# A change to a kernel

A Trainium2 kernel in Tile for eight cores. Each change is traced through the code before it is run; then its result is given, and at the end why.

## The inputs

From the reference program:

~~~python
D_MODEL = 1024
BATCH = 1
SEQ = 2048
DEPTH = 1
CONV_WIDTH = D_MODEL
CONV_GROUPS = 8
CONV_KERNEL = 31
SGU_WIDTH = D_MODEL
SGU_HEADS = 8
SGU_HEAD_DIM = SGU_WIDTH // SGU_HEADS
CHUNK = 128
EPS = 1e-6
OFF_A_VAL = 0
OFF_A_GLU = OFF_A_VAL + CONV_WIDTH
OFF_A_SILU = OFF_A_GLU + CONV_WIDTH
OFF_B_U = OFF_A_SILU + CONV_WIDTH
OFF_B_V = OFF_B_U + SGU_WIDTH
OFF_B_SILU = OFF_B_V + SGU_WIDTH
OFF_G_A = OFF_B_SILU + SGU_WIDTH
OFF_G_B = OFF_G_A + D_MODEL
IN_COLS = OFF_G_B + D_MODEL
kernel_name = "hybrid_conformer_conv_gmlp_adaln"
_first_inputs = setup_float32
_narrow_inputs = setup_float32
~~~

The reference program's inputs, by name, type and shape, before any split over the cores:

~~~text
x: bfloat16 [1, 2048, 1024]
c: bfloat16 [1, 1024]
w_ada: bfloat16 [1, 1024, 3072]
b_ada: bfloat16 [1, 3072]
g_pre: bfloat16 [1, 1024]
w_in: bfloat16 [1, 1024, 8192]
conv_w: bfloat16 [1, 31, 1024]
conv_b: bfloat16 [1, 1024]
conv_ln_g: bfloat16 [1, 1024]
conv_ln_b: bfloat16 [1, 1024]
w_conv_out: bfloat16 [1, 1024, 1024]
sgu_ln_g: bfloat16 [1, 1024]
sgu_ln_b: bfloat16 [1, 1024]
w_sgu: bfloat16 [1, 8, 128, 128]
b_sgu: bfloat16 [1, 8, 128]
w_sgu_out: bfloat16 [1, 1024, 1024]
w_o: bfloat16 [1, 1024, 1024]
g_final: bfloat16 [1024]
~~~

## The kernel

This version passes the check below.

~~~python
import concourse.bass as bass
from concourse import mybir
from concourse.libnrt import PhysicalAddress, get_dma_mask_from_physical, logical_to_physical_core_id
from concourse.masks import make_identity
AF = mybir.ActivationFunctionType
ALU = mybir.AluOpType
BF = mybir.dt.bfloat16
F32 = mybir.dt.float32
I32 = mybir.dt.int32
P = 128
KO = 8
T = 256
H = 32
NT = T + H
AW = 290
RW = 284
EPS = 1e-6
GROUPS = [list(range(8))]
def input_shard_spec():
    c = ("core_a", "core_b", "hbm")
    return {"w_ada": (None, None, c), "b_ada": (None, c)}
def kernel(tc, ins, outs):
    nc = tc.nc
    out = outs[0][0]
    pid = nc.sync.partition_id()
    pidv = nc.vector.partition_id()
    SYNC = mybir.DependencyInfo(mybir.DependencyClass.Sync, mybir.DependencyReason.DATA)
    def rsqrt(pool, v, name):
        shp = list(v.shape)
        yi = pool.tile(shp, I32, name=name + "_y")
        t = pool.tile(shp, F32, name=name + "_t")
        nc.vector.tensor_scalar(yi[:], v[:].bitcast(I32), 1, None, ALU.logical_shift_right)
        nc.vector.tensor_scalar(yi[:], yi[:], -1.0, float(0x5F3759DF), ALU.mult, ALU.add)
        yf = yi[:].bitcast(F32)
        for it in range(3):
            nc.vector.tensor_mul(t[:], yf, yf)
            nc.vector.scalar_tensor_tensor(out=t[:], in0=t[:], scalar=-0.5, in1=v[:], op0=ALU.mult, op1=ALU.mult)
            o = v[:] if it == 2 else yf
            nc.vector.scalar_tensor_tensor(out=o, in0=t[:], scalar=1.5, in1=yf, op0=ALU.add, op1=ALU.mult)
    with (
        tc.sbuf_pool(name="const", bufs=1) as cp,
        tc.sbuf_pool(name="work", bufs=1) as wk,
        tc.sbuf_pool(name="w", bufs=12) as wp,
        tc.tile_pool(name="dr", bufs=1, space=bass.MemoryType.DRAM) as dp,
        tc.psum_pool(name="mm", bufs=6) as pp,
        tc.psum_pool(name="sm", bufs=2) as sp,
        tc.manual_schedule(engines={mybir.EngineType.PE}),
    ):
        def after(d, other, reason="order"):
            tc.add_manual_dep(d.ins, other.ins.name, SYNC, reason=reason)
            return d
        c8 = cp.tile([KO, P], BF, name="c8")
        nc.scalar.dma_start(out=c8[:], in_=ins["c"].rearrange("a (ko p) -> (a ko) p", p=P))
        wada = cp.tile([P, KO, 384], BF, name="wada")
        wav = ins["w_ada"][0].rearrange("(ko p) n -> p ko n", p=P)
        for ks in (slice(0, 3), slice(3, 8)):
            nc.sync.dma_start(out=wada[:, ks, :], in_=wav[:, ks, :])
        x = ins["x"][0]
        xh = cp.tile([H, 1024], BF, name="xh")
        xo = cp.tile([P, 2, 1024], BF, name="xo")
        for t in range(2):
            nc.sync.dma_start(out=xo[:, t, :], in_=x[bass.ds(pid * T + t * P, P), :])
        nc.sync.dma_start(out=xh[:], in_=x[bass.ds(((pid + 7) & 7) * T + (T - H), H), :])
        bada = cp.tile([1, 384], BF, name="bada")
        nc.scalar.dma_start(out=bada[:], in_=ins["b_ada"][:, :])
        GPRE, CB, CLG, CLB = range(4)
        rows = cp.tile([32, P], BF, name="rows")
        def load_row(eng, i, nm):
            eng.dma_start(out=rows[8 * i:8 * i + 8, :], in_=ins[nm].rearrange("a (ko p) -> (a ko) p", p=P))
        load_row(nc.scalar, GPRE, "g_pre")
        w_in = ins["w_in"][0].rearrange("(ko p) n -> p ko n", p=P)
        def load_w(src, c0, dep=None):
            t = wp.tile([P, KO, 256], BF, name="wchunk")
            d = nc.sync.dma_start(out=t[:], in_=src[:, :, c0:c0 + 256])
            if dep is not None:
                after(d, dep, "gather of mod first")
            return t
        with tc.manual_schedule(engines={mybir.EngineType.DVE, mybir.EngineType.Activation}):
            warm = cp.tile([P, 512], BF, name="warm")
            nc.vector.memset(warm[:], 0.0)
            epst = cp.tile([P, 1], F32, name="epst")
            nc.vector.memset(epst[:], EPS)
            tl = cp.tile([P, 1], F32, name="tl")
            nc.scalar.activation(tl[:], epst[:], AF.Sqrt)
            ident = cp.tile([P, P], BF, name="ident")
            make_identity(nc, ident[:])
            ms = cp.tile([P, 3], F32, name="ms")
            nc.vector.memset(ms[:], 1.0)
            onec = cp.tile([P, P], BF, name="onec")
            nc.vector.memset(onec[:], 1.0)
            mtab = cp.tile([P, 8], F32, name="mtab")
            nc.vector.memset(mtab[:], 1.0)
            nc.vector.memset(mtab[:, 0:1], 0.0)
            maskh = cp.tile([P, 1], F32, name="maskh")
            nc.vector.tensor_copy(maskh[:], mtab[:, bass.ds(pidv, 1)])
            identf = cp.tile([8, 8], F32, name="identf")
            nc.vector.tensor_copy(identf[:], ident[0:8, 0:8])
            tri = cp.tile([P, P], BF, name="tri")
            nc.gpsimd.affine_select(out=tri[:], in_=onec[:], compare_op=ALU.is_ge, fill=0.0, base=0,
                                    pattern=[[1, P]], channel_multiplier=-1)
            for i, nm in ((CB, "conv_b"), (CLG, "conv_ln_g"), (CLB, "conv_ln_b")):
                load_row(nc.gpsimd, i, nm)
            cw = wk.tile([P, 1024], BF, name="cw")
            nc.gpsimd.memset(cw[:], 0.0)
            for j in range(4):
                n = 8 if j < 3 else 7
                nc.gpsimd.dma_start(out=cw[32 * j:32 * j + n, :], in_=ins["conv_w"][0][j::4, :])
            wps = sp.tile([P, 512], F32, name="wps", tag="small")
            def keep_warm(n):
                for _ in range(n):
                    nc.tensor.matmul(wps[:], lhsT=warm[:, 0:P], rhs=warm[:], start=True, stop=True)
            keep_warm(6)
            cps_ = sp.tile([P, KO], BF, name="cps_", tag="small")
            nc.tensor.transpose(cps_[:], c8[:], ident[0:8, 0:8])
            cT = cp.tile([P, KO], BF, name="cT")
            nc.vector.tensor_copy(cT[:], cps_[:])
            mps = sp.tile([1, 384], F32, name="mps", tag="small")
            for ko in range(KO):
                nc.tensor.matmul(mps[:], lhsT=cT[:, ko:ko + 1], rhs=wada[:, ko, :],
                                 start=(ko == 0), stop=(ko == KO - 1))
            mrow = cp.tile([1, 384], F32, name="mrow")
            madd = nc.vector.tensor_add(mrow[:], mps[:], bada[:])
            gpp = sp.tile([P, KO], BF, name="gpp", tag="small")
            nc.tensor.transpose(gpp[:], rows[0:8, :], ident[0:8, 0:8])
            wps = sp.tile([P, 512], F32, name="wps", tag="small")
            keep_warm(10)
            j0 = wk.tile([P, 1024], BF, name="j0", tag="T8")
            nc.scalar.activation(j0[:], xo[:, 0, :], AF.Square, accum_out=ms[:, 0:1])
            j1 = wk.tile([P, 1024], BF, name="j1", tag="T3")
            nc.vector.scalar_tensor_tensor(out=j1[:], in0=xo[:, 1, :], scalar=1.0, in1=xo[:, 1, :],
                                           op0=ALU.mult, op1=ALU.mult, accum_out=ms[:, 1:2])
            gpre = cp.tile([P, KO], F32, name="gpre")
            nc.vector.tensor_copy(gpre[:], gpp[:])
            jh = wk.tile([H, 1024], BF, name="jh", tag="T9")
            nc.scalar.activation(jh[:], xh[:], AF.Square, accum_out=ms[0:H, 2:3])
            std = cp.tile([P, 3], F32, name="std")
            nc.scalar.activation(std[:], ms[:], AF.Sqrt, bias=epst[:], scale=1.0 / 1024.0)
            rstd = cp.tile([P, 3], F32, name="rstd")
            nc.vector.reciprocal(rstd[:], std[:])
            xn = wk.tile([P, 2, 1024], BF, name="xn", tag="T1")
            xhn = wk.tile([H, 1024], BF, name="xhn", tag="T4")
            for q in range(2):
                qs = slice(512 * q, 512 * q + 512)
                nc.vector.tensor_scalar(xn[:, 0, qs], xo[:, 0, qs], rstd[:, 0:1], None, ALU.mult)
                nc.scalar.activation(xn[:, 1, qs], xo[:, 1, qs], AF.Identity, scale=rstd[:, 1:2])
                nc.vector.tensor_scalar(xhn[:, qs], xh[:, qs], rstd[0:H, 2:3], None, ALU.mult)
            mall = cp.tile([8, 384], F32, name="mall")
            tp = [pp.tile([P, 3, NT], BF, name=f"tp{q}", tag="mm") for q in range(3)]
            tps = [tp[ko // 3][:, ko % 3, :] for ko in range(KO)]
            def x_transposes(kos):
                for ko in kos:
                    ks = slice(ko * P, (ko + 1) * P)
                    for t in range(2):
                        nc.tensor.transpose(tps[ko][:, H + t * P:H + (t + 1) * P], xn[:, t, ks], ident[:])
            x_transposes(range(KO))
            for ko in range(KO):
                nc.tensor.transpose(tps[ko][:, 0:H], xhn[:, ko * P:(ko + 1) * P], ident[0:H, 0:H])
        with tc.collective(replica_groups=GROUPS, shared_outs=[mall[:]], sems=1) as cc:
            (recv,) = cc.sems
            inc = cc.remote_dma_broadcast_einops(mall[:], mrow[:], remote_sem=recv, repeat="R p f -> S (R p) f")
            cc.wait_inc(recv, inc, acquire=[mall[:]])
        modp = sp.tile([P, 24], F32, name="modp", tag="small")
        for m in range(3):
            nc.tensor.transpose(modp[:, m::3], mall[:, m * P:(m + 1) * P], identf[:])
        keep_warm(1)
        shift = cp.tile([P, KO], F32, name="shift")
        nc.scalar.copy(shift[:], modp[:, 0:8])
        sc = cp.tile([P, KO], F32, name="sc")
        nc.vector.scalar_tensor_tensor(out=sc[:], in0=modp[:, 8:16], scalar=1.0, in1=gpre[:],
                                       op0=ALU.add, op1=ALU.mult)
        hT = cp.tile([P, KO, NT], BF, name="hT")
        for ko in range(KO):
            if ko not in (1, 3, 6):
                hlast = nc.vector.tensor_scalar(hT[:, ko, :], tps[ko], sc[:, ko:ko + 1], shift[:, ko:ko + 1],
                                                ALU.mult, ALU.add)
            else:
                nc.scalar.activation(hT[:, ko, :], tps[ko], AF.Identity, bias=shift[:, ko:ko + 1],
                                     scale=sc[:, ko:ko + 1])
        tg = cp.tile([P, 1], F32, name="tg")
        nc.scalar.activation(tg[:], hT[:, 6, 0:1], AF.Gelu)
        WT = wk.tile([P, 32, 32], BF, name="WT")
        after(nc.vector.transpose(WT[:].rearrange("p b m -> p (b m)"), cw[:]), hlast)
        E = cp.tile([P, 32], BF, name="E")
        after(nc.vector.tensor_add(E[:], ident[:, 0:32], ident[:, 32:64]), hlast)
        nc.vector.tensor_add(E[:], E[:], ident[:, 64:96])
        nc.vector.tensor_add(E[:], E[:], ident[:, 96:128])
        pair = {}
        for n in (64, 32):
            pair[n] = cp.tile([P, P], F32, name=f"pair{n}")
            for j in range(P // n):
                if n == 64:
                    after(nc.vector.tensor_add(pair[n][:, 64 * j:64 * j + 64], ident[:, 0:64], ident[:, 64:128]), hlast)
                else:
                    nc.vector.tensor_copy(pair[n][:, 32 * j:32 * j + 32], E[:])
        nc.vector.tensor_scalar(E[:], E[:], 0.5, None, ALU.mult)
        Rt = []
        tanhs = []
        for hf in range(2):
            a = wk.tile([P, 4, AW], BF, name="a", bufs=2)
            nc.gpsimd.memset(a[:, :, NT:AW], 0.0)
            for q in range(2):
                wg = load_w(w_in, 1024 + 512 * hf + 256 * q, madd if hf or q else None)
                wv = load_w(w_in, 512 * hf + 256 * q, madd)
                pss = [pp.tile([P, NT], F32, name=f"gv{k}", tag="mm") for k in range(4)]
                order = [(k, ko) for k in range(4) for ko in range(KO)]
                if not (hf or q):
                    order.sort(key=lambda o: (o[0] == 3, o[1], o[0]))
                for k, ko in order:
                    i, w = k // 2, (wg, wv)[k % 2]
                    nc.tensor.matmul(pss[k][:], lhsT=w[:, ko, i * P:(i + 1) * P], rhs=hT[:, ko, :],
                                     start=(ko == 0), stop=(ko == KO - 1))
                for i in range(2):
                    g = 2 * q + i
                    gp, vp = pss[2 * i:2 * i + 2]
                    th = wk.tile([P, NT], F32, name="th", bufs=2)
                    tanhs.append(nc.scalar.activation(th[:], gp[:], AF.Tanh, scale=0.5))
                    nc.vector.scalar_tensor_tensor(out=a[:, g, 0:NT], in0=th[:], scalar=1.0, in1=vp[:],
                                                   op0=ALU.add, op1=ALU.mult)
            nc.vector.tensor_scalar(a[:, :, 0:H], a[:, :, 0:H], maskh[:], None, ALU.mult)
            ad = dp.tile([512, AW], BF, name=f"ad{hf}")
            nc.gpsimd.dma_start(out=ad[:].rearrange("(g c) u -> c g u", c=P), in_=a[:])
            R = wk.tile([P, 16, RW], BF, name=f"R{hf}", tag=f"E{1 + hf}")
            for j in range(4):
                nc.gpsimd.dma_start(out=R[32 * j:32 * j + 32, :, :],
                                    in_=ad[:].rearrange("(b c) u -> c b u", c=32)[:, :, 2 + j:2 + j + RW])
            Rt.append(R)
        wsg = wk.tile([P, 8, P], BF, name="wsg")
        after(nc.gpsimd.dma_start(out=wsg[:], in_=ins["w_sgu"][0].rearrange("h t s -> t h s")), tanhs[1])
        bsr = wk.tile([1, 8, P], BF, name="bsr")
        after(nc.gpsimd.dma_start(out=bsr[:], in_=ins["b_sgu"][:, :, :]), tanhs[1])
        slg = wk.tile([P, 1024], BF, name="slg")
        slb = wk.tile([P, 1024], BF, name="slb")
        after(nc.gpsimd.dma_start(out=slg[:], in_=ins["sgu_ln_g"][0, :].partition_broadcast(P)), tanhs[1])
        after(nc.gpsimd.dma_start(out=slb[:], in_=ins["sgu_ln_b"][0, :].partition_broadcast(P)), tanhs[1])
        gfin = {}
        for n in (64, 32):
            gfin[n] = cp.tile([P, 8 * n], BF, name=f"gfin{n}")
            for j in range(P // n):
                after(nc.gpsimd.dma_start(out=gfin[n][n * j:n * j + n, :],
                                          in_=ins["g_final"][8 * n * j:8 * n * j + 8 * n].partition_broadcast(n)),
                      tanhs[7])
        vps = sp.tile([P, 32], BF, name="vps", tag="small")
        nc.tensor.transpose(vps[:], rows[:], ident[0:32, 0:32])
        vec = cp.tile([P, 4, KO], F32, name="vec")
        nc.vector.tensor_copy(vec[:].rearrange("p v k -> p (v k)"), vps[:])
        gv = wk.tile([P, 2, 1024], BF, name="gv", tag="T9")
        st = wk.tile([P, 2, 2, 6], F32, name="st")
        for hf in range(2):
            wv = [load_w(w_in, 4096 + 512 * hf + 256 * q) for q in range(2)]
            for t in range(2):
                vp = pp.tile([P, 512], F32, name="vp2", tag="mm")
                for q in range(2):
                    for ko in range(KO):
                        nc.tensor.matmul(vp[:, 256 * q:256 * q + 256], lhsT=hT[:, ko, H + t * P:H + (t + 1) * P],
                                         rhs=wv[q][:, ko, :], start=(ko == 0), stop=(ko == KO - 1))
                nc.scalar.activation(gv[:, t, 512 * hf:512 * (hf + 1)], vp[:], AF.Gelu)
                nc.vector.bn_stats(st[:, t, hf, :], gv[:, t, 512 * hf:512 * (hf + 1)])
        wsT = wk.tile([P, 8, P], BF, name="wsT")
        for hh in range(2):
            tp = sp.tile([P, 4, P], BF, name="wtp", tag="small")
            for i in range(4):
                nc.tensor.transpose(tp[:, i, :], wsg[:, hh * 4 + i, :], ident[:])
            nc.vector.tensor_mul(wsT[:, hh * 4:hh * 4 + 4, :], tp[:], tri[:].unsqueeze(1).broadcast_to([P, 4, P]))
        mv = wk.tile([P, 2, 2], F32, name="mv")
        vn = wk.tile([P, 2, 1024], BF, name="vn", tag="T7")
        for t in range(2):
            nc.vector.bn_aggr(mv[:, t, :], st[:, t, :, :].rearrange("p a b -> p (a b)"))
        rv = wk.tile([P, 2], F32, name="rv")
        nc.vector.tensor_scalar(rv[:], mv[:, :, 1], EPS, None, ALU.add)
        rsqrt(wk, rv, "rv")
        for t in range(2):
            nc.vector.tensor_scalar(vn[:, t, :], gv[:, t, :], mv[:, t, 0:1], rv[:, t:t + 1],
                                    ALU.subtract, ALU.mult)
            nc.vector.tensor_mul(vn[:, t, :], vn[:, t, :], slg[:])
            nc.vector.tensor_add(vn[:, t, :], vn[:, t, :], slb[:])
        def proj(c0, func, dst, scale=1.0, part=range(4)):
            for q in part:
                w = load_w(w_in, c0 + 256 * q)
                ps = pp.tile([P, 2, T], F32, name="ps", tag="mm")
                for i in range(2):
                    cs = slice(i * P, (i + 1) * P)
                    for ko in range(KO):
                        nc.tensor.matmul(ps[:, i, :], lhsT=w[:, ko, cs], rhs=hT[:, ko, H:NT],
                                         start=(ko == 0), stop=(ko == KO - 1))
                act = nc.scalar.activation(dst[:, 2 * q:2 * q + 2, :], ps[:], func, scale=scale)
            return act
        gu = wk.tile([P, KO, T], BF, name="gu", tag="T3")
        proj(3072, AF.Gelu, gu)
        mallb = cp.tile([8, 384], BF, name="mallb")
        nc.vector.tensor_copy(mallb[:], mall[:])
        gate = cp.tile([P, 1024], BF, name="gate")
        for hf in range(2):
            gp = pp.tile([P, 512], F32, name="gtp", tag="mm")
            for R_, c0, n, o in (((5, 128, 256, 0), (6, 0, 256, 256)), ((6, 256, 128, 0), (7, 0, 384, 128)))[hf]:
                nc.tensor.matmul(gp[:, o:o + n], lhsT=ident[0:8, R_:R_ + 1].broadcast_to([8, P]),
                                 rhs=mallb[:, c0:c0 + n], start=True, stop=True)
            nc.vector.tensor_scalar(gate[:, 512 * hf:512 * hf + 512], gp[:], 0.5, None, ALU.mult)
        sz = wk.tile([P, KO, T], BF, name="sz", tag="T4")
        proj(5120, AF.Silu, sz, part=(0, 1))
        sg = wk.tile([P, KO, T], BF, name="sg", tag="T5")
        YB = wk.tile([P, KO, T], BF, name="YB")
        for h in range(8):
            s_ps = pp.tile([P, 2, P], F32, name="sps", tag="mm")
            for t in range(2):
                nc.tensor.matmul(s_ps[:, t, :], lhsT=vn[:, t, h * P:(h + 1) * P], rhs=wsT[:, h, :],
                                 start=True, stop=False)
                nc.tensor.matmul(s_ps[:, t, :], lhsT=onec[0:1, :], rhs=bsr[0:1, h, :], start=False, stop=True)
            nc.vector.tensor_mul(sg[:, h, :], s_ps[:].rearrange("p a b -> p (a b)"), gu[:, h, :])
        proj(5120, AF.Silu, sz, part=(2, 3))
        for q in range(4):
            nc.vector.tensor_mul(YB[:, 2 * q:2 * q + 2, :], sg[:, 2 * q:2 * q + 2, :], sz[:, 2 * q:2 * q + 2, :])
        Wd = wk.tile([P, 32, 8, 32], BF, name="Wd", tag="E0")
        for q in range(16):
            bs = slice(2 * q, 2 * q + 2)
            eng = nc.gpsimd if q % 8 < 3 else nc.vector
            eng.tensor_tensor(Wd[:, bs, :, :], WT[:, bs, 0:8].unsqueeze(3).broadcast_to([P, 2, 8, 32]),
                              E[:].unsqueeze(1).unsqueeze(1).broadcast_to([P, 2, 8, 32]), ALU.mult)
        y = wk.tile([P, KO, T], BF, name="y", tag="T1")
        ysq = wk.tile([P, KO, T], BF, name="ysq", tag="T8")
        ydone = []
        for g in range(KO):
            cps = pp.tile([P, T], F32, name="cps", tag="mm")
            R = Rt[g // 4]
            for m in range(8):
                for i in range(4):
                    nc.tensor.matmul(cps[32 * i:32 * i + 32, :], lhsT=Wd[:, 4 * g + i, m, :],
                                     rhs=R[:, (4 * g + i) % 16, 4 * m:4 * m + T],
                                     start=(m == 0), stop=(m == 7), tile_position=(0, 32 * i))
            ydone.append(nc.vector.tensor_scalar(y[:, g, :], cps[:], vec[:, CB, g:g + 1], None, ALU.add))
            nc.scalar.activation(ysq[:, g, :], cps[:], AF.Square, bias=vec[:, CB, g:g + 1])
        wo = wk.tile([P, KO, 1024], BF, name="wo")
        wov = ins["w_o"][0].rearrange("(ko p) n -> p ko n", p=P)
        for j in range(4):
            after(nc.gpsimd.dma_start(out=wo[:, :, 256 * j:256 * j + 256], in_=wov[:, :, 256 * j:256 * j + 256]),
                  ydone[2 * j])
        for j in range(4):
            cs = slice(256 * j, 256 * j + 256)
            nc.gpsimd.tensor_tensor(wo[:, :, cs], wo[:, :, cs], gate[:, cs].unsqueeze(1).broadcast_to([P, KO, 256]),
                                    ALU.mult)
        sza = wk.tile([P, KO, T], BF, name="sza", tag="T4")
        proj(2048, AF.Silu, sza)
        stp = sp.tile([P, 2, 2], F32, name="stp", tag="small")
        for t in range(2):
            for k, src in enumerate((y, ysq)):
                for g in range(KO):
                    nc.tensor.matmul(stp[:, t, k:k + 1], lhsT=src[:, g, t * P:(t + 1) * P], rhs=onec[:, 0:1],
                                     start=(g == 0), stop=(g == KO - 1))
        sts = wk.tile([P, 2, 2], F32, name="sts")
        nc.vector.tensor_scalar(sts[:], stp[:], 1.0 / 1024.0, None, ALU.mult)
        var = wk.tile([P, 2], F32, name="var")
        nc.vector.tensor_mul(var[:], sts[:, :, 0], sts[:, :, 0])
        nc.vector.tensor_sub(var[:], sts[:, :, 1], var[:])
        nc.vector.tensor_scalar(var[:], var[:], 0.0, EPS, ALU.max, ALU.add)
        rsqrt(wk, var, "var")
        dg = wk.tile([P, 2, 2, P], BF, name="dg")
        for t in range(2):
            nc.vector.tensor_scalar(dg[:, 0, t, :], ident[:], sts[:, t, 0:1], None, ALU.mult)
            nc.vector.tensor_scalar(dg[:, 1, t, :], ident[:], var[:, t:t + 1], None, ALU.mult)
        sB = wk.tile([P, KO, T], BF, name="sB", tag="T5")
        sA = wk.tile([P, KO, T], BF, name="sA", tag="T3")
        proj(7168, AF.Tanh, sB, 0.5, (0, 1))
        bps = sp.tile([P, 2, T], F32, name="bps", tag="small")
        for k in range(2):
            nc.tensor.matmul(bps[:, k, :], lhsT=onec[:], rhs=dg[:, k, :, :].rearrange("p t c -> p (t c)"),
                             start=True, stop=True)
        proj(7168, AF.Tanh, sB, 0.5, (2, 3))
        bst = wk.tile([P, 2, T], BF, name="bst")
        nc.vector.tensor_copy(bst[:], bps[:])
        YA = wk.tile([P, KO, T], BF, name="YA", tag="T7")
        yc = wk.tile([P, KO, T], BF, name="yc", tag="T8")
        yd = wk.tile([P, KO, T], BF, name="yd", tag="T9")
        for q in range(4):
            gs = slice(2 * q, 2 * q + 2)
            nc.vector.tensor_sub(yc[:, gs, :], y[:, gs, :], bst[:, 0:1, :].broadcast_to([P, 2, T]))
            nc.vector.tensor_mul(yc[:, gs, :], yc[:, gs, :], bst[:, 1:2, :].broadcast_to([P, 2, T]))
            for g in (2 * q, 2 * q + 1):
                nc.scalar.activation(yd[:, g, :], yc[:, g, :], AF.Silu, bias=vec[:, CLB, g:g + 1],
                                     scale=vec[:, CLG, g:g + 1])
            nc.vector.tensor_mul(YA[:, gs, :], yd[:, gs, :], sza[:, gs, :])
        ga = proj(6144, AF.Tanh, sA, 0.5)
        after(nc.scalar.activation(tl[:], sA[:, 7, 0:1], AF.Sqrt, scale=0.0, bias=epst[:]), ga)
        wcv = ins["w_conv_out"][0].rearrange("(ko p) n -> p ko n", p=P)
        wsv = ins["w_sgu_out"][0].rearrange("(ko p) n -> p ko n", p=P)
        wsl = [load_w(wsv, 256 * q) for q in range(4)]
        wcl = [load_w(wcv, 256 * q) for q in range(4)]
        waves = [(0, 64), (64, 64), (128, 64), (192, 32), (224, 32)]
        mBs, mTs, fps, sss = {}, {}, {}, {}
        def out_proj(w, wl, Y, halves):
            r0, n = waves[w]
            for hf in range(halves):
                m = KO // halves
                ps = pp.tile([P, m, n], F32, name="ops", tag="mm")
                for i in range(m):
                    o = hf * m + i
                    for ko in range(KO):
                        nc.tensor.matmul(ps[:, i, :], lhsT=wl[o // 2][:, ko, (o % 2) * P:(o % 2) * P + P],
                                         rhs=Y[:, ko, r0:r0 + n], start=(ko == 0), stop=(ko == KO - 1))
                yield hf * m, m, ps
        def stage_B(w):
            r0, n = waves[w]
            mB = wk.tile([P, KO, n], BF, name=f"mB{n}", bufs=2)
            for o, m, ps in out_proj(w, wsl, YB, 1):
                nc.vector.scalar_tensor_tensor(out=mB[:], in0=sB[:, :, r0:r0 + n],
                                               scalar=1.0, in1=ps[:], op0=ALU.add, op1=ALU.mult)
            mBs[w] = mB
        def stage_A(w):
            r0, n = waves[w]
            mT = wk.tile([P, KO, n], BF, name=f"mT{n}", bufs=2)
            for o, m, ps in out_proj(w, wcl, YA, 2):
                mA = wk.tile([P, m, n], BF, name=f"mA{n}", bufs=2)
                nc.vector.scalar_tensor_tensor(out=mA[:], in0=sA[:, o:o + m, r0:r0 + n],
                                               scalar=1.0, in1=ps[:], op0=ALU.add, op1=ALU.mult)
                nc.vector.tensor_add(mT[:, o:o + m, :], mA[:], mBs[w][:, o:o + m, :])
            mTs[w] = mT
        def stage_O(w):
            r0, n = waves[w]
            t, ro0 = divmod(r0, P)
            c = 8 * n
            ps = pp.tile([P, c], F32, name="fps", tag="mm")
            for k in range(KO + 1):
                ko = KO if k == 0 else k - 1
                for j in range(P // n):
                    cs = slice(c * j, c * j + c)
                    lt = ident[:, ro0:ro0 + n] if ko == KO else mTs[w][:, ko, :]
                    rh = xo[:, t, cs] if ko == KO else wo[:, ko, cs]
                    nc.tensor.matmul(ps[n * j:n * j + n, :], lhsT=lt, rhs=rh, start=(k == 0),
                                     stop=(k == KO), tile_position=(0, n * j))
            jk = wk.tile([P, c], BF, name=f"jk{n}")
            ss = wk.tile([P, 1], F32, name="ss", bufs=2)
            nc.scalar.activation(jk[:], ps[:], AF.Square, accum_out=ss[:])
            fps[w], sss[w] = ps, ss
        def stage_P(w):
            r0, n = waves[w]
            c, J = 8 * n, P // n
            ro = wk.tile([P, c], BF, name=f"ro{w}")
            sps = sp.tile([P, 1], F32, name="sps2", tag="small")
            nc.tensor.matmul(sps[:], lhsT=pair[n][:], rhs=sss[w][:], start=True, stop=True)
            sd = wk.tile([P, 1], F32, name="sd", bufs=2)
            nc.scalar.activation(sd[:], sps[:], AF.Sqrt, bias=epst[:], scale=1.0 / 1024.0)
            nc.vector.reciprocal(sd[:], sd[:])
            nc.vector.scalar_tensor_tensor(out=ro[:], in0=fps[w][:], scalar=sd[:], in1=gfin[n][:],
                                           op0=ALU.mult, op1=ALU.mult)
            o_view = out.rearrange("(s r) (j c) -> j r s c", s=8, j=J)[:, r0:r0 + n]
            every = wk.tile([P, 8, c], BF, name=f"every{w}", tag=f"E{w}")
            with tc.collective(replica_groups=GROUPS, shared_outs=[every[:]], sems=1, stream=f"wave{w}") as cc:
                (recv,) = cc.sems
                for arm in tc.SwitchCoreId([mybir.EngineType.Pool, mybir.EngineType.SP], n=256):
                    rank = arm.logical % 8
                    phys = [logical_to_physical_core_id(arm.logical - rank + r, arm.node_id_4, trn_type="TRN2")
                            for r in range(8)]
                    if rank:
                        to = PhysicalAddress.from_phys(phys[0], node_id=arm.node_id_4)
                        cc.remote_dma(every[:, rank, :], ro[:], remote_sem=recv, pid=to.pnc,
                                      routing_id=to.rid,
                                      dma_engine_mask=get_dma_mask_from_physical(phys[rank], phys[0]))
                    else:
                        k = sum(bin(get_dma_mask_from_physical(phys[r], phys[0])).count("1") for r in range(1, 8))
                        for j in range(J):
                            nc.sync.dma_start(out=o_view[j, :, 0, :], in_=ro[n * j:n * j + n, :])
                        cc.wait_entry_barrier(synchronizes=[every[:]])
                        cc.wait_inc(recv, k, acquire=[every[:]])
                        for j in range(J):
                            eng = nc.sync if j % 2 else nc.gpsimd
                            eng.dma_start(out=o_view[j, :, 1:8, :], in_=every[n * j:n * j + n, 1:8, :])
        stage_B(0)
        stage_A(0)
        for w in range(1, len(waves)):
            stage_B(w)
            stage_O(w - 1)
            stage_A(w)
            stage_P(w - 1)
        stage_O(len(waves) - 1)
        stage_P(len(waves) - 1)
~~~

## The check

Each version is built for the chip and then run in the instruction-level simulator with its race detector on. The run must end, and the outputs must be finite and agree with the reference within bounds. A version can fail by a data race, a semaphore race, a deadlock, NaN or inf, wrong values, a read of memory that it has not written, or a refusal by the build. The simulator fills memory that was never written with NaN and refuses most reads of bytes that still belong to an earlier tile. Tile gives a tile its slot at its first write; tiles of one tag take their slots in the order in which the code first writes them, while other ready work may be reordered; a deadlock over slots is found when the kernel is built.

## Change 1, to the kernel above

~~~diff
--- before.py
+++ after.py
@@ -56,11 +56,12 @@
         for ks in (slice(0, 3), slice(3, 8)):
             nc.sync.dma_start(out=wada[:, ks, :], in_=wav[:, ks, :])
         x = ins["x"][0]
-        xh = cp.tile([H, 1024], BF, name="xh")
+        xh = cp.tile([P, 256], BF, name="xh")
         xo = cp.tile([P, 2, 1024], BF, name="xo")
         for t in range(2):
             nc.sync.dma_start(out=xo[:, t, :], in_=x[bass.ds(pid * T + t * P, P), :])
-        nc.sync.dma_start(out=xh[:], in_=x[bass.ds(((pid + 7) & 7) * T + (T - H), H), :])
+        xhv = x[bass.ds(((pid + 7) & 7) * T + (T - H), H), :].rearrange("r (q c) -> q r c", q=4)
+        nc.sync.dma_start(out=xh[:], in_=xhv)
         bada = cp.tile([1, 384], BF, name="bada")
         nc.scalar.dma_start(out=bada[:], in_=ins["b_ada"][:, :])
         GPRE, CB, CLG, CLB = range(4)
@@ -84,7 +85,7 @@
             nc.scalar.activation(tl[:], epst[:], AF.Sqrt)
             ident = cp.tile([P, P], BF, name="ident")
             make_identity(nc, ident[:])
-            ms = cp.tile([P, 3], F32, name="ms")
+            ms = cp.tile([P, 4], F32, name="ms")
             nc.vector.memset(ms[:], 1.0)
             onec = cp.tile([P, P], BF, name="onec")
             nc.vector.memset(onec[:], 1.0)
@@ -98,6 +99,13 @@
             tri = cp.tile([P, P], BF, name="tri")
             nc.gpsimd.affine_select(out=tri[:], in_=onec[:], compare_op=ALU.is_ge, fill=0.0, base=0,
                                     pattern=[[1, P]], channel_multiplier=-1)
+            E = cp.tile([P, 32], BF, name="E")
+            nc.vector.tensor_add(E[:], ident[:, 0:32], ident[:, 32:64])
+            nc.vector.tensor_add(E[:], E[:], ident[:, 64:96])
+            nc.vector.tensor_add(E[:], E[:], ident[:, 96:128])
+            pair = {n: cp.tile([P, P], F32, name=f"pair{n}") for n in (64, 32)}
+            nc.vector.tensor_copy(pair[32][:].rearrange("p (j r) -> p j r", r=32),
+                                  E[:].unsqueeze(1).broadcast_to([P, 4, 32]))
             for i, nm in ((CB, "conv_b"), (CLG, "conv_ln_g"), (CLB, "conv_ln_b")):
                 load_row(nc.gpsimd, i, nm)
             cw = wk.tile([P, 1024], BF, name="cw")
@@ -126,35 +134,41 @@
             keep_warm(10)
             j0 = wk.tile([P, 1024], BF, name="j0", tag="T8")
             nc.scalar.activation(j0[:], xo[:, 0, :], AF.Square, accum_out=ms[:, 0:1])
+            CU = 704
             j1 = wk.tile([P, 1024], BF, name="j1", tag="T3")
-            nc.vector.scalar_tensor_tensor(out=j1[:], in0=xo[:, 1, :], scalar=1.0, in1=xo[:, 1, :],
+            nc.vector.scalar_tensor_tensor(out=j1[:, 0:CU], in0=xo[:, 1, 0:CU], scalar=1.0, in1=xo[:, 1, 0:CU],
                                            op0=ALU.mult, op1=ALU.mult, accum_out=ms[:, 1:2])
-            gpre = cp.tile([P, KO], F32, name="gpre")
-            nc.vector.tensor_copy(gpre[:], gpp[:])
-            jh = wk.tile([H, 1024], BF, name="jh", tag="T9")
-            nc.scalar.activation(jh[:], xh[:], AF.Square, accum_out=ms[0:H, 2:3])
+            jh = wk.tile([P, 256], BF, name="jh", tag="T9")
+            nc.scalar.activation(jh[:], xh[:], AF.Square, accum_out=ms[:, 3:4])
+            nc.scalar.activation(j1[:, CU:1024], xo[:, 1, CU:1024], AF.Square, accum_out=ms[:, 2:3])
+            hps = sp.tile([P, 1], F32, name="hps", tag="small")
+            nc.tensor.matmul(hps[:], lhsT=pair[32][:], rhs=ms[:, 3:4], start=True, stop=True)
+            nc.vector.tensor_add(ms[:, 1:2], ms[:, 1:2], ms[:, 2:3])
+            nc.vector.tensor_copy(ms[:, 2:3], hps[:])
             std = cp.tile([P, 3], F32, name="std")
-            nc.scalar.activation(std[:], ms[:], AF.Sqrt, bias=epst[:], scale=1.0 / 1024.0)
+            nc.scalar.activation(std[:], ms[:, 0:3], AF.Sqrt, bias=epst[:], scale=1.0 / 1024.0)
             rstd = cp.tile([P, 3], F32, name="rstd")
             nc.vector.reciprocal(rstd[:], std[:])
             xn = wk.tile([P, 2, 1024], BF, name="xn", tag="T1")
-            xhn = wk.tile([H, 1024], BF, name="xhn", tag="T4")
-            for q in range(2):
-                qs = slice(512 * q, 512 * q + 512)
-                nc.vector.tensor_scalar(xn[:, 0, qs], xo[:, 0, qs], rstd[:, 0:1], None, ALU.mult)
-                nc.scalar.activation(xn[:, 1, qs], xo[:, 1, qs], AF.Identity, scale=rstd[:, 1:2])
-                nc.vector.tensor_scalar(xhn[:, qs], xh[:, qs], rstd[0:H, 2:3], None, ALU.mult)
+            xhn = wk.tile([P, 256], BF, name="xhn", tag="T4")
+            gpre = cp.tile([P, KO], F32, name="gpre")
+            nc.scalar.activation(xn[:, 1, 512:1024], xo[:, 1, 512:1024], AF.Identity, scale=rstd[:, 1:2])
+            nc.vector.tensor_scalar(xn[:, 0, 0:512], xo[:, 0, 0:512], rstd[:, 0:1], None, ALU.mult)
+            nc.vector.tensor_scalar(xn[:, 1, 0:512], xo[:, 1, 0:512], rstd[:, 1:2], None, ALU.mult)
+            nc.vector.tensor_scalar(xhn[:], xh[:], rstd[:, 2:3], None, ALU.mult)
+            nc.vector.tensor_scalar(xn[:, 0, 512:1024], xo[:, 0, 512:1024], rstd[:, 0:1], None, ALU.mult)
+            nc.vector.tensor_copy(gpre[:], gpp[:])
             mall = cp.tile([8, 384], F32, name="mall")
-            tp = [pp.tile([P, 3, NT], BF, name=f"tp{q}", tag="mm") for q in range(3)]
-            tps = [tp[ko // 3][:, ko % 3, :] for ko in range(KO)]
-            def x_transposes(kos):
-                for ko in kos:
-                    ks = slice(ko * P, (ko + 1) * P)
-                    for t in range(2):
-                        nc.tensor.transpose(tps[ko][:, H + t * P:H + (t + 1) * P], xn[:, t, ks], ident[:])
-            x_transposes(range(KO))
-            for ko in range(KO):
-                nc.tensor.transpose(tps[ko][:, 0:H], xhn[:, ko * P:(ko + 1) * P], ident[0:H, 0:H])
+            tp = [pp.tile([P, 4, T], BF, name=f"tp{q}", tag="mm") for q in range(2)]
+            tph = pp.tile([P, 2, P], BF, name="tph", tag="mm")
+            for q in range(4):
+                for t in range(2):
+                    nc.tensor.transpose(tp[0][:, q, t * P:(t + 1) * P], xn[:, t, q * P:(q + 1) * P], ident[:])
+            for b in range(2):
+                nc.tensor.transpose(tph[:, b, :], xhn[:, b * P:(b + 1) * P], ident[:])
+            for q in range(4, KO):
+                for t in range(2):
+                    nc.tensor.transpose(tp[1][:, q - 4, t * P:(t + 1) * P], xn[:, t, q * P:(q + 1) * P], ident[:])
         with tc.collective(replica_groups=GROUPS, shared_outs=[mall[:]], sems=1) as cc:
             (recv,) = cc.sems
             inc = cc.remote_dma_broadcast_einops(mall[:], mrow[:], remote_sem=recv, repeat="R p f -> S (R p) f")
@@ -169,30 +183,22 @@
         nc.vector.scalar_tensor_tensor(out=sc[:], in0=modp[:, 8:16], scalar=1.0, in1=gpre[:],
                                        op0=ALU.add, op1=ALU.mult)
         hT = cp.tile([P, KO, NT], BF, name="hT")
-        for ko in range(KO):
-            if ko not in (1, 3, 6):
-                hlast = nc.vector.tensor_scalar(hT[:, ko, :], tps[ko], sc[:, ko:ko + 1], shift[:, ko:ko + 1],
-                                                ALU.mult, ALU.add)
-            else:
-                nc.scalar.activation(hT[:, ko, :], tps[ko], AF.Identity, bias=shift[:, ko:ko + 1],
-                                     scale=sc[:, ko:ko + 1])
+        with tc.manual_schedule(engines={mybir.EngineType.DVE, mybir.EngineType.Activation}):
+            for ko in range(KO):
+                for dst, src in ((hT[:, ko, H:NT], tp[ko // 4][:, ko % 4, :]),
+                                 (hT[:, ko, 0:H], tph[:, ko % 2, 32 * (ko // 2):32 * (ko // 2) + 32])):
+                    if ko not in (1, 4, 6):
+                        hlast = nc.vector.tensor_scalar(dst, src, sc[:, ko:ko + 1], shift[:, ko:ko + 1],
+                                                        ALU.mult, ALU.add)
+                    else:
+                        nc.scalar.activation(dst, src, AF.Identity, bias=shift[:, ko:ko + 1], scale=sc[:, ko:ko + 1])
         tg = cp.tile([P, 1], F32, name="tg")
         nc.scalar.activation(tg[:], hT[:, 6, 0:1], AF.Gelu)
         WT = wk.tile([P, 32, 32], BF, name="WT")
         after(nc.vector.transpose(WT[:].rearrange("p b m -> p (b m)"), cw[:]), hlast)
-        E = cp.tile([P, 32], BF, name="E")
-        after(nc.vector.tensor_add(E[:], ident[:, 0:32], ident[:, 32:64]), hlast)
-        nc.vector.tensor_add(E[:], E[:], ident[:, 64:96])
-        nc.vector.tensor_add(E[:], E[:], ident[:, 96:128])
-        pair = {}
-        for n in (64, 32):
-            pair[n] = cp.tile([P, P], F32, name=f"pair{n}")
-            for j in range(P // n):
-                if n == 64:
-                    after(nc.vector.tensor_add(pair[n][:, 64 * j:64 * j + 64], ident[:, 0:64], ident[:, 64:128]), hlast)
-                else:
-                    nc.vector.tensor_copy(pair[n][:, 32 * j:32 * j + 32], E[:])
-        nc.vector.tensor_scalar(E[:], E[:], 0.5, None, ALU.mult)
+        after(nc.vector.tensor_scalar(E[:], E[:], 0.5, None, ALU.mult), hlast)
+        for j in range(2):
+            after(nc.vector.tensor_add(pair[64][:, 64 * j:64 * j + 64], ident[:, 0:64], ident[:, 64:128]), hlast)
         Rt = []
         tanhs = []
         for hf in range(2):
@@ -226,8 +232,9 @@
             Rt.append(R)
         wsg = wk.tile([P, 8, P], BF, name="wsg")
         after(nc.gpsimd.dma_start(out=wsg[:], in_=ins["w_sgu"][0].rearrange("h t s -> t h s")), tanhs[1])
-        bsr = wk.tile([1, 8, P], BF, name="bsr")
-        after(nc.gpsimd.dma_start(out=bsr[:], in_=ins["b_sgu"][:, :, :]), tanhs[1])
+        bsr = wk.tile([P, 8, P], BF, name="bsr")
+        after(nc.gpsimd.dma_start(out=bsr[:].rearrange("p h t -> p (h t)"),
+                                  in_=ins["b_sgu"][0].rearrange("h t -> (h t)").partition_broadcast(P)), tanhs[1])
         slg = wk.tile([P, 1024], BF, name="slg")
         slb = wk.tile([P, 1024], BF, name="slb")
         after(nc.gpsimd.dma_start(out=slg[:], in_=ins["sgu_ln_g"][0, :].partition_broadcast(P)), tanhs[1])
@@ -303,9 +310,10 @@
             s_ps = pp.tile([P, 2, P], F32, name="sps", tag="mm")
             for t in range(2):
                 nc.tensor.matmul(s_ps[:, t, :], lhsT=vn[:, t, h * P:(h + 1) * P], rhs=wsT[:, h, :],
-                                 start=True, stop=False)
-                nc.tensor.matmul(s_ps[:, t, :], lhsT=onec[0:1, :], rhs=bsr[0:1, h, :], start=False, stop=True)
-            nc.vector.tensor_mul(sg[:, h, :], s_ps[:].rearrange("p a b -> p (a b)"), gu[:, h, :])
+                                 start=True, stop=True)
+            nc.vector.tensor_add(sg[:, h, :].rearrange("p (a b) -> p a b", a=2), s_ps[:],
+                                 bsr[:, h:h + 1, :].broadcast_to([P, 2, P]))
+            nc.vector.tensor_mul(sg[:, h, :], sg[:, h, :], gu[:, h, :])
         proj(5120, AF.Silu, sz, part=(2, 3))
         for q in range(4):
             nc.vector.tensor_mul(YB[:, 2 * q:2 * q + 2, :], sg[:, 2 * q:2 * q + 2, :], sz[:, 2 * q:2 * q + 2, :])
@@ -383,10 +391,11 @@
         wsv = ins["w_sgu_out"][0].rearrange("(ko p) n -> p ko n", p=P)
         wsl = [load_w(wsv, 256 * q) for q in range(4)]
         wcl = [load_w(wcv, 256 * q) for q in range(4)]
+        groups = [(0, 64), (64, 64), (128, 64), (192, 64)]
         waves = [(0, 64), (64, 64), (128, 64), (192, 32), (224, 32)]
         mBs, mTs, fps, sss = {}, {}, {}, {}
         def out_proj(w, wl, Y, halves):
-            r0, n = waves[w]
+            r0, n = groups[w]
             for hf in range(halves):
                 m = KO // halves
                 ps = pp.tile([P, m, n], F32, name="ops", tag="mm")
@@ -397,14 +406,14 @@
                                          rhs=Y[:, ko, r0:r0 + n], start=(ko == 0), stop=(ko == KO - 1))
                 yield hf * m, m, ps
         def stage_B(w):
-            r0, n = waves[w]
+            r0, n = groups[w]
             mB = wk.tile([P, KO, n], BF, name=f"mB{n}", bufs=2)
             for o, m, ps in out_proj(w, wsl, YB, 1):
                 nc.vector.scalar_tensor_tensor(out=mB[:], in0=sB[:, :, r0:r0 + n],
                                                scalar=1.0, in1=ps[:], op0=ALU.add, op1=ALU.mult)
             mBs[w] = mB
         def stage_A(w):
-            r0, n = waves[w]
+            r0, n = groups[w]
             mT = wk.tile([P, KO, n], BF, name=f"mT{n}", bufs=2)
             for o, m, ps in out_proj(w, wcl, YA, 2):
                 mA = wk.tile([P, m, n], BF, name=f"mA{n}", bufs=2)
@@ -421,7 +430,7 @@
                 ko = KO if k == 0 else k - 1
                 for j in range(P // n):
                     cs = slice(c * j, c * j + c)
-                    lt = ident[:, ro0:ro0 + n] if ko == KO else mTs[w][:, ko, :]
+                    lt = ident[:, ro0:ro0 + n] if ko == KO else mTs[r0 // 64][:, ko, r0 % 64:r0 % 64 + n]
                     rh = xo[:, t, cs] if ko == KO else wo[:, ko, cs]
                     nc.tensor.matmul(ps[n * j:n * j + n, :], lhsT=lt, rhs=rh, start=(k == 0),
                                      stop=(k == KO), tile_position=(0, n * j))
@@ -464,10 +473,12 @@
                             eng.dma_start(out=o_view[j, :, 1:8, :], in_=every[n * j:n * j + n, 1:8, :])
         stage_B(0)
         stage_A(0)
-        for w in range(1, len(waves)):
+        for w in range(1, 4):
             stage_B(w)
             stage_O(w - 1)
             stage_A(w)
             stage_P(w - 1)
-        stage_O(len(waves) - 1)
-        stage_P(len(waves) - 1)
+        stage_O(3)
+        stage_O(4)
+        stage_P(3)
+        stage_P(4)
~~~

### Trace

1. The hunks in order.
- `xh` becomes [128,256], loaded through a `q r c` view of 32 rows of x.
- `ms` grows to four columns.
- `E` and `pair` move up; `pair[32]` is filled by one broadcast copy.
- The squares split at CU = 704, and `jh` sums quarter rows into column 3. A new PSUM tile `hps` (tag "small") adds the quarters. `gpre` moves behind the normalisation. `xhn` is [128,256]; `tp` is two tiles plus `tph` (tag "mm").
- hT comes from `tp` and `tph` under a manual DVE/Activation order.
- The scale of `E` and the `pair[64]` adds follow `hlast`.
- `bsr` spreads over 128 partitions, and the bias matmul becomes a DVE add.
- `groups` of 64 feed B and A; O maps waves to groups; the wave loop is reshaped.

2. Halo layout. The view [4,32,256] in q, r, c order has 32768 elements, as has `xh`; partition 32q+r receives row r, columns 256q to 256q+255. Does the transposed halo match? `tph[:, b, :]` transposes columns 128b of `xhn`, so column 32q+r of it is row r, x columns 256q+128b. For ko the read is b = ko % 2, q = ko // 2: ko=0 gives column 0, ko=3 gives 256+128=384, ko=7 gives 768+128=896, each 128·ko. The layout is right.

3. Row sums. `pair[32][p, 32j+r] = E[p, r]`, which is 1 where p mod 32 = r; the copy precedes the 0.5 scaling of E, which waits on `hlast`. `hps` at partition m is therefore the sum over the four quarters of row m mod 32, on all 128 partitions, as `rstd[:, 2:3]` against `xhn` needs. Column 1 gets the 704-part plus the 320-part before column 2 is overwritten. The arithmetic holds if `hps` can be written.

4. Slots of tag "small": bufs=2, and the first writes in code order are first `wps`, `cps_`, `mps`, `gpp`, second `wps`, `hps`, `modp`. Slots by hand:
- first `wps` in slot 0, written by `keep_warm(6)`;
- `cps_` in slot 1, freed by the copy into `cT`;
- `mps` in slot 0 once the six matmuls end, freed by `madd`;
- `gpp` in slot 1, written by `nc.tensor.transpose(gpp[:], rows[0:8, :], ident[0:8, 0:8])`;
- second `wps` in slot 0, written by `keep_warm(10)`.

5. Which slot is free for `hps`? Its first write is `nc.tensor.matmul(hps[:], lhsT=pair[32][:], rhs=ms[:, 3:4], start=True, stop=True)`. Is slot 0 given back after `keep_warm(10)`? `keep_warm` writes whatever `wps` names at the call. After the rebind that is the second tile, and an unchanged `keep_warm(1)` stands after the `modp` transposes. That is an accessor of the second `wps`, so its release lies behind it. PE runs under the outer `tc.manual_schedule(engines={mybir.EngineType.PE})`, so that call follows the `hps` matmul on PE. Slot 0 cannot come free first.

6. Is slot 1 given back? The sole reader of `gpp` is `nc.vector.tensor_copy(gpre[:], gpp[:])`. Before the change it stood right after the `j1` square. Now it is the last DVE instruction of the block, after `nc.vector.tensor_copy(ms[:, 2:3], hps[:])`, the reciprocal and four `tensor_scalar` calls. The block is inside `tc.manual_schedule(engines={mybir.EngineType.DVE, mybir.EngineType.Activation})`, so DVE keeps this code order. Could DVE reach `gpre` without `hps`? The copy from `hps` stands in front of it and needs the `hps` matmul. The Trainium skill's PSUM page gives VectorE a strict FIFO queue, so nothing passes a blocked copy.

7. The cycle is: the `hps` matmul needs slot 0 or 1; slot 1 needs the `gpre` copy; the `gpre` copy is behind the `hps` copy on DVE; the `hps` copy needs the `hps` matmul. The other branch, slot 0, needs `keep_warm(1)`, which is behind the `hps` matmul on PE. Neither branch opens. In the earlier version `modp` was the next tile after the second `wps`, and `gpre` had already freed slot 1, which is why `keep_warm(1)` did no harm there. The cycle depends on no timing.

8. Tag "mm": `tp[0]` and `tp[1]` take 4·256·2 = 2048 bytes, one bank each, and `tph` 512 bytes; three of six slots. The transposes write bf16 in unit-step even runs, and such a transpose never accumulates by the PSUM page, so shared banks keep their values. The four gate tiles `gv0` to `gv3` need one of the `tp` slots, freed by the hT reads, as before.

9. SGU bias. `bsr[p, h, t]` is the same row on every partition; s_ps is [token-channel, 2, 128], and `bsr[:, h:h+1, :].broadcast_to([P, 2, P])` adds b[h, t] along the free dimension, the value that `onec[0:1, :]` times `bsr[0:1, h, :]` gave. One PSUM input and one SBUF input on DVE are legal.

10. Waves. `groups[3]` is 192 to 255; O(3) with r0=192 reads `mTs[3][:, ko, 0:32]`, and O(4) with r0=224 reads 32:64. O(0) reads `mTs[0]` with r0 % 64 = 0. B and A run for 0 to 3. `ss` and `sd` with bufs=2 hold waves 3 and 4 together. PSUM for two `fps` fits six slots. No index leaves its tile.

11. Weighing: the layout, row sums, bias and wave indices come out right, while `hps` has no slot on any order. Slot conflicts of this kind are found at build, before any value is computed. The forecast is a deadlock on the "small" PSUM tag, between `hps`, the delayed `gpre` copy and the still-live second `wps`.

Verdict before the run: it deadlocks (chance of passing: 4 in 100).

### Result

The version deadlocked.

~~~text
concourse.bass_interp.DeadlockException: Deadlock detected!
Tile hps_215 (needed by I-216, InstMatmult from kernel.py::145) is waiting for a slot of tag 'small' of pool 'sm' (bufs=2); all of that tag's slots are held by gpp_195, wps_197.
Tile wchunk_645 (needed by I-646, InstDMACopy from kernel.py::75) is waiting for a slot of tag 'wchunk' (without tag= or offset=, a tile's tag is its name) of pool 'w' (bufs=12); all of that tag's slots are held by wchunk_298, wchunk_300, wchunk_344, wchunk_346, wchunk_400, wchunk_402, wchunk_446, wchunk_448, wchunk_522, wchunk_524, wchunk_564, wchunk_566.
If the tiles on a line above must be live at the same time, raise bufs= for their tag or give some of them another tag.
Core 0, ins I-218, InstTensorCopy from kernel.py::147 deadlocked waiting for instruction I-216, InstMatmult from kernel.py::145 to complete in instruction I-218
Core 0, ins I-220, InstActivation from kernel.py::149 deadlocked waiting for instruction I-218, InstTensorCopy from kernel.py::147 to complete in instruction I-220
Core 0, ins I-222, InstReciprocal from kernel.py::151 deadlocked waiting for instruction I-220, InstActivation from kernel.py::149 to complete in instruction I-222
Core 0, ins I-222, InstReciprocal from kernel.py::151 deadlocked waiting for instruction I-218, InstTensorCopy from kernel.py::147 to start in instruction I-222
Core 0, ins I-226, InstActivation from kernel.py::155 deadlocked waiting for instruction I-222, InstReciprocal from kernel.py::151 to complete in instruction I-226
Core 0, ins I-226, InstActivation from kernel.py::155 deadlocked waiting for instruction I-220, InstActivation from kernel.py::149 to start in instruction I-226
Core 0, ins I-227, InstTensorScalarPtr from kernel.py::156 deadlocked waiting for instruction I-222, InstReciprocal from kernel.py::151 to complete in instruction I-227
[cut]
~~~

## Trying a fix

Steps 5 to 7 of the trace found it. `hps_215` (I-216) waits while `gpp_195` and `wps_197` hold both `small` slots; I-218 is the `hps` copy blocking DVE before the `gpre` copy. Restoring that copy ahead frees `gpp`; `wchunk_645` is likely fallout. The message is cut.

~~~diff
--- before.py
+++ after.py
@@ -139,4 +139,6 @@
             nc.vector.scalar_tensor_tensor(out=j1[:, 0:CU], in0=xo[:, 1, 0:CU], scalar=1.0, in1=xo[:, 1, 0:CU],
                                            op0=ALU.mult, op1=ALU.mult, accum_out=ms[:, 1:2])
+            gpre = cp.tile([P, KO], F32, name="gpre")
+            nc.vector.tensor_copy(gpre[:], gpp[:])
             jh = wk.tile([P, 256], BF, name="jh", tag="T9")
             nc.scalar.activation(jh[:], xh[:], AF.Square, accum_out=ms[:, 3:4])
@@ -152,5 +154,4 @@
             xn = wk.tile([P, 2, 1024], BF, name="xn", tag="T1")
             xhn = wk.tile([P, 256], BF, name="xhn", tag="T4")
-            gpre = cp.tile([P, KO], F32, name="gpre")
             nc.scalar.activation(xn[:, 1, 512:1024], xo[:, 1, 512:1024], AF.Identity, scale=rstd[:, 1:2])
             nc.vector.tensor_scalar(xn[:, 0, 0:512], xo[:, 0, 0:512], rstd[:, 0:1], None, ALU.mult)
@@ -158,5 +159,4 @@
             nc.vector.tensor_scalar(xhn[:], xh[:], rstd[:, 2:3], None, ALU.mult)
             nc.vector.tensor_scalar(xn[:, 0, 512:1024], xo[:, 0, 512:1024], rstd[:, 0:1], None, ALU.mult)
-            nc.vector.tensor_copy(gpre[:], gpp[:])
             mall = cp.tile([8, 384], F32, name="mall")
             tp = [pp.tile([P, 4, T], BF, name=f"tp{q}", tag="mm") for q in range(2)]
~~~

The `gpre` copy needs only the `gpp` transpose, which PE issues before the `hps` matmul. It frees one slot for `hps`; the `hps` copy then frees it for `modp`, while the second `wps` keeps the other until `keep_warm(1)`. No tile or byte is added. The remaining risk is a fault that the deadlock hid, in the `xh` view, the bias rounding or the last two waves; their shapes and indices recount correctly. Chance of passing: 88 in 100.

The patched version passed the check.

The run confirms that the moved copy opens the cycle and that no second fault lay behind it in the check; the patched version was not run on a chip. The forecast's "needs only the `gpp` transpose" is too narrow: DVE order also puts the copy behind the `j1` square. The patch cures the fault. It gives up the copy's late place after normalisation. Giving `keep_warm(1)` a tile of its own would be another place to mend, not tested.

## Why change 1 failed

Tile gives a slot back only after all accessors of its tile, and a later call of a helper counts as one. The deadlock message names the holders but does not state this rule; it comes from how Tile releases tiles. Before the change the live second `wps` did no harm: no tile of the tag came between it and `modp`, and the `gpre` copy stood early, with nothing on `modp` ahead of it.

On a chip. The build stops while the instructions are being ordered, so no program exists and nothing reaches a chip.

The trace in hindsight. The forecast was right. Steps 5 to 7 decided it. Step 10's slots and indices recount correctly. Step 8's count of three slots is right, but only two of `gv0` to `gv3` are gate tiles: the odd ones are made from `wv` and hold the values. Step 9's "token-channel" is wrong: `lhsT=vn[:, t, h * P:(h + 1) * P]` puts the channels of head h on the partitions of `s_ps`, with the tokens along the free dimension; the sum it derives is still right. The `wchunk_645` line was not foreseen. The patched version leaves the quarter-row load, `tph`, `hps`, the spread `bsr` and the regrouped waves as the change made them, so its pass supports the results of steps 2, 3, 8, 9 and 10.

To carry over. When a new tile enters a tag whose slots may all be held, list every accessor of the tiles that hold them, later calls of a helper such as `keep_warm` included. At least one holder must be able to finish all its accessors without waiting, through data or a fixed engine order, for the new tile's first write or for anything that needs it.
